# A change to a kernel

A Trainium2 kernel in Tile for eight cores. Each change is traced through the code before it is run; then its result is given, and at the end why.

## The inputs

From the reference program:

~~~python
D_MODEL = 2048
BATCH = 1
SEQ = 256
DEPTH = 2
CHUNK = 64
QB = 128
HEAD_DIM = 64
A_HEADS = 16
A_KV_HEADS = 4
WINDOW = 128
WINDOW_CHUNKS = WINDOW // CHUNK
B_HEADS = 16
KV_RANK = 256
IDX_HEADS = 8
IDX_DIM = 64
TOPK_MAX = 256
C_HEADS = 16
C_HEAD_DIM = 128
NUM_BUCKETS = 32
MAX_DISTANCE = 128
D_FF = 5632
CONV_W = 3
EPS = 1e-6
N_EVEN = (DEPTH + 1) // 2
N_ODD = DEPTH // 2
EVEN_SPLITS = (A_HEADS * HEAD_DIM, A_KV_HEADS * HEAD_DIM, A_KV_HEADS * HEAD_DIM,
               B_HEADS * HEAD_DIM, KV_RANK, IDX_HEADS * IDX_DIM, IDX_DIM, IDX_HEADS)
EVEN_IN = sum(EVEN_SPLITS)
MIX_WIDTH_EVEN = (A_HEADS + B_HEADS) * HEAD_DIM
MIX_WIDTH_ODD = C_HEADS * C_HEAD_DIM
kernel_name = 'hybrid_chunk_causal_swa_dsa_stickbreak_convffn'
_drawn_inputs = setup_float32
def setup_float32(seed: int = 0) -> dict:
    key = jax.random.key(0)
    ks = jax.random.split(key, 21)
    D = D_MODEL
    def nrm(k, shape, scale):
        return jax.random.normal(k, shape, jnp.float32) * scale
    return {
        'x': nrm(ks[0], (BATCH, SEQ, D), 1.0),
        'c': nrm(ks[1], (BATCH, D), 1.0),
        'rel_bias': nrm(ks[2], (NUM_BUCKETS, A_HEADS + B_HEADS), 0.5),
        'ada_w': nrm(ks[3], (DEPTH, D, 6 * D), D ** -0.5),
        'ada_b': nrm(ks[4], (DEPTH, 6 * D), 0.02),
        'norm_mix_g': 1.0 + nrm(ks[5], (DEPTH, D), 0.02),
        'norm_ffn_g': 1.0 + nrm(ks[6], (DEPTH, D), 0.02),
        'ev_w_in': nrm(ks[7], (N_EVEN, D, EVEN_IN), D ** -0.5),
        'ev_kv_norm_g': 1.0 + nrm(ks[8], (N_EVEN, KV_RANK), 0.02),
        'ev_w_uk': nrm(ks[9], (N_EVEN, B_HEADS, HEAD_DIM, KV_RANK), KV_RANK ** -0.5),
        'ev_w_uv': nrm(ks[10], (N_EVEN, B_HEADS, KV_RANK, HEAD_DIM), KV_RANK ** -0.5),
        'ev_sinks': nrm(ks[11], (N_EVEN, A_HEADS), 0.5),
        'ev_w_out': nrm(ks[12], (N_EVEN, MIX_WIDTH_EVEN, D), MIX_WIDTH_EVEN ** -0.5),
        'od_w_in': nrm(ks[13], (N_ODD, D, 3 * MIX_WIDTH_ODD), D ** -0.5),
        'od_w_out': nrm(ks[14], (N_ODD, MIX_WIDTH_ODD, D), MIX_WIDTH_ODD ** -0.5),
        'ffn_w_up': nrm(ks[15], (DEPTH, D, 2 * D_FF), D ** -0.5),
        'ffn_conv_w': nrm(ks[16], (DEPTH, CONV_W, 2 * D_FF), CONV_W ** -0.5),
        'ffn_conv_b': nrm(ks[17], (DEPTH, 2 * D_FF), 0.02),
        'ffn_w_down': nrm(ks[18], (DEPTH, D_FF, D), D_FF ** -0.5),
        'final_g': 1.0 + nrm(ks[19], (D,), 0.02),
    }
def setup_float32(seed=0):
    import zlib
    import numpy as np
    out = dict(_drawn_inputs(seed))
    spreads = {}
    factors = {'norm_mix_g': 3.079,
     'norm_ffn_g': 3.011,
     'ev_kv_norm_g': 8.0,
     'ev_sinks': 64.0,
     'ffn_conv_b': 3.607,
     'final_g': 8.296}
    for name, (base, spread) in spreads.items():
        noise = np.random.default_rng([zlib.crc32(name.encode()), seed]).standard_normal(out[name].shape)
        drawn = base * np.exp(spread * noise) if base else spread * noise
        out[name] = __import__('jax').numpy.asarray(drawn.astype(out[name].dtype))
    for name, factor in factors.items():
        out[name] = (out[name] * factor).astype(out[name].dtype)
    return out
def setup_inputs():
    return {k: jnp.asarray(v).astype(jnp.bfloat16) for k, v in setup_float32(0).items()}
~~~

## The kernel

This version passes the check below. Parts that the changes do not touch are left out, as marked.

~~~python
import numpy as np
import ml_dtypes
from concourse import mybir, masks
import concourse.bass as bass
BF, F32, F16 = mybir.dt.bfloat16, mybir.dt.float32, mybir.dt.float16
AF = mybir.ActivationFunctionType
OP = mybir.AluOpType
# ... lines 8 to 13 stand in the diff
_BUCKETS = [b for b, n in _RUNS for _ in range(n)]
def input_shard_spec():
# ... lines 16 to 23 left out
def _tables():
# ... lines 25 to 29 left out
    dmask = np.where(k[:, None] < k[None, :], 0.0, NEG)
    ones = np.ones((128, 128))
    tab = np.concatenate([ident, anti, nlow, strict, dmask, ones, -ones], axis=1)
    onehot = np.zeros((32, 384))
# ... lines 34 to 40 stand in the diff
    nc = tc.nc
    V, S, T, G, SP = nc.vector, nc.scalar, nc.tensor, nc.gpsimd, nc.sync
# ... lines 43 to 45 left out
    tab_d, onehot_d, valid_d, sel_d = [nc.inline_tensor(a, name=n) for a, n in ((tab_np, "tab_d"), (onehot_np, "onehot_d"), (valid_np, "valid_d"), (sel_np, "sel_d"))]
    from contextlib import ExitStack
    with ExitStack() as es:
        P = es.enter_context(tc.sbuf_pool(name="p", bufs=1))
        W = es.enter_context(tc.sbuf_pool(name="w", bufs=1))
        A = es.enter_context(tc.sbuf_pool(name="a", bufs=2))
        PS = es.enter_context(tc.psum_pool(name="ps", bufs=1))
# ... lines 53 to 58 stand in the diff
            return PS.tile([128, n], dt, name="ps_" + tag, tag=tag, bufs=bufs)
        def pss():
            return ps(tag="st", bufs=2)
        def psa(dt=F32):
            return ps(dt=dt, tag="at", bufs=2)
# ... lines 64 to 66 left out
        def wdma(dst, src):
            d = SP.dma_start(out=dst, in_=src)
            if len(recent) >= 2:
                tc.add_manual_dep(d.ins, recent[-2].ins.name,
                                  mybir.DependencyInfo(mybir.DependencyClass.Sync, mybir.DependencyReason.DATA),
# ... lines 72 to 94 stand in the diff
            for i in range(2):
                t = w4([128, 8, 256], f"ada{l}{j}{i}")
                wdma(t[:], ada_v[:, l, 8 * i:8 * i + 8, j, bass.ds(pid * 256, 256)])
                ts.append(t)
            return ts
        ada_t = {}
# ... lines 101 to 109 stand in the diff
        kvg = pid // 2
        w_kv = w4([128, 16, 128], "w_kv")
        w_qa = w4([128, 16, 128], "w_qa")
        w_qb = w4([128, 16, 128], "w_qb")
        wdma(w_qa[:], win[:, :, bass.ds(pid * 128, 128)])
# ... lines 115 to 137 stand in the diff
        for t in range(2):
            SP.dma_start(out=uv[:, t], in_=ins["ev_w_uv"][0].rearrange("h (t p) d -> p t h d", p=128)[:, t])
        cvr = pt([16, 768], BF, "cvr")
        cw_v = ins["ffn_conv_w"].rearrange("l t (g f) -> (l t g) f", g=2)
        cb_v = ins["ffn_conv_b"].rearrange("l (g f) -> (l g) f", g=2)
        SP.dma_start(out=cvr[0:12, 0:704], in_=cw_v[:, bass.ds(pid * 704, 704)])
        SP.dma_start(out=cvr[12:16, 0:704], in_=cb_v[:, bass.ds(pid * 704, 704)])
        def load_out(name, src):
            v = src.rearrange("(k p) f -> p k f", p=128)
            ts = []
            for i in range(2):
                t = w4([128, 8, 256], f"{name}{i}")
                wdma(t[:], v[:, 8 * i:8 * i + 8])
                ts.append(t)
            return ts
# ... lines 153 to 172 stand in the diff
        ada_t[0, 2] = load_ada(0, 2)
        w_out0 = load_out("wo", ins["ev_w_out"][0])
# ... lines 175 to 179 left out
        identh = pt([128, 128], F16, "identh")
        V.tensor_copy(identh[:], ident)
        identf = pt([128, 128], F32, "identf")
# ... lines 183 to 188 stand in the diff
        V.memset(epst[:], EPS)
        def stt(out_, in0, scalar, in1, op0, op1):
            V.scalar_tensor_tensor(out=out_, in0=in0, scalar=scalar, in1=in1, op0=op0, op1=op1)
        HM = pt([128, 8, 2, 256], F16, "HM")
        HL = pt([128, 8, 2, 256], BF, "HL")
# ... lines 194 to 207 stand in the diff
            sem = cc.sems[used[0]]
            used[0] += 1
            cc.remote_dma_broadcast_einops(dst, src, remote_sem=sem, **kw)
            cc.wait_inc(sem, 16, acquire=[dst])
        x = pt([128, 2, 256], F32, "x")
        pst = ps(dt=BF)
        for ft in range(2):
# ... lines 215 to 217 left out
        cols = pt([128, 2, 18], F32, "cols")
        pst = ps(dt=BF)
        for ft in range(2):
# ... lines 221 to 225 left out
        V.tensor_scalar(out=t1[:], in0=cf[:], scalar1=-80.0, scalar2=None, op0=OP.max)
# ... lines 227 to 229 left out
        V.tensor_tensor(out=cf[:], in0=cf[:], in1=t1[:], op=OP.mult)
# ... lines 231 to 234 left out
        V.tensor_tensor(out=cact[:, :, 1], in0=pc[:, 0:16], in1=cact[:, :, 0], op=OP.subtract)
        mods = pt([128, 12, 2], F32, "mods")
        gsc = pt([128, 4, 2], F32, "gsc")
        def mod(l, j):
            ts = ada_t[l, j]
            pm = pss()
            for ft in range(2):
                for k in range(16):
                    T.matmul(pm[:, 2 * ft:2 * ft + 2], ts[k // 8][:, k % 8, ft * 128:ft * 128 + 128], cact[:, k],
                             start=(k == 0), stop=(k == 15))
            m = mods[:, l * 6 + j]
            V.tensor_reduce(out=m, in_=pm[:, 0:4].rearrange("p (a b) -> p a b", b=2), axis=AX.X, op=OP.add)
            V.tensor_tensor(out=m, in0=m, in1=cols[:, :, l * 6 + j], op=OP.add)
            if j in (1, 4):
                n = (12 if j == 1 else 14) + l
# ... lines 250 to 296 stand in the diff
        V.tensor_copy(ubf[:], pst[0:4, 0:384])
        u_d = tc.dram_tile([4, 384], BF, name="u_d")
        S.dma_start(out=u_d[:], in_=ubf[:])
        BT = pt([128, 4, 256], BF, "BT")
        ud = u_d[:]
        S.dma_start(out=BT[:], in_=bass.AP(ud.tensor, ud.offset, [[1, 128], [384, 4], [1, 256]]))
# ... lines 303 to 307 left out
        V.tensor_scalar(out=nsink[:], in0=sinkf[:], scalar1=-1.0, scalar2=None, op0=OP.mult)
        ukT = pt([128, 2, 128], BF, "ukT")
# ... lines 310 to 326 left out
        KA = [pt([128, 256], F16, f"KA{h}") for h in range(2)]
        KB = [pt([128, 256], F16, f"KB{h}") for h in range(2)]
        for h in range(2):
            V.memset(KA[h][64 * (1 - h):64 * (1 - h) + 64], 0.0)
            V.memset(KB[h][64 * (1 - h):64 * (1 - h) + 64], 0.0)
        VA = pt([128, 2, 192], F16, "VA")
# ... lines 333 to 440 stand in the diff
            nm = at([128, 2], F32, "nm")
            V.tensor_reduce(out=nm[:], in_=sv, axis=AX.X, op=OP.max, negate=True)
            if not dsa:
                V.tensor_tensor(out=nm[:], in0=nm[:], in1=nsink[:], op=OP.min)
            pr = at([128, 2, 256], F16, "pr")
            den = at([128, 2], F32, "den")
            for h in range(2):
                S.activation(pr[:, h, 0:nk], sv[:, h], AF.Exp, bias=nm[:, h:h + 1], accum_out=den[:, h:h + 1])
            if not dsa:
                es_ = at([128, 2], F32, "es")
                V.tensor_tensor(out=es_[:], in0=nm[:], in1=sinkf[:], op=OP.add)
                S.activation(es_[:], es_[:], AF.Exp)
                V.tensor_tensor(out=den[:], in0=den[:], in1=es_[:], op=OP.add)
# ... lines 454 to 459 stand in the diff
                    c = (h * nkt + kt) * 128
                    T.transpose(ptp[:, c:c + 128], pr[:, h, 128 * kt:128 * kt + 128], identh[:])
            pT = at([128, 4, 128], F16, "pT")
            V.tensor_copy(pT[:, 0:2 * nkt].rearrange("p a b -> p (a b)"), ptp[:, 0:2 * nk])
            po = pss()
            n = 0
            for h in range(2):
                for kt in range(nkt):
# ... lines 468 to 482 stand in the diff
            for ft in range(2):
                for k in range(16):
                    R, t = (k % 8, k // 8) if l == 0 else (k // 2, k % 2)
                    T.matmul(p[:, 128 * ft:128 * ft + 128], w[k // 8][:, k % 8, 128 * ft:128 * ft + 128], OBv[hb][:, R, t],
                             start=(k == 0), stop=(k == 15))
# ... lines 488 to 496 stand in the diff
            def conv(p, acc, cs, hbv):
                if hbv == 0:
                    S.activation(acc, p[:, 0:128], AF.Identity, scale=cs[2], bias=cs[3])
# ... lines 500 to 505 left out
            def gate(dst, g, v, np_):
                t = at([128, 128], F32, "gt")
                V.tensor_scalar(out=t[0:np_], in0=g, scalar1=-80.0, scalar2=None, op0=OP.max)
                S.activation(t[0:np_], t[0:np_], AF.Exp, scale=-1.0)
                S.activation(t[0:np_], t[0:np_], AF.Ln, bias=1.0)
# ... lines 511 to 531 stand in the diff
            acc1 = at([128, 128], F32, "acc1")
            V.tensor_copy(acc1[0:64], acc[64:128])
            gate(mid[hb][0:64, 5], acc[0:64], acc1[0:64], 64)
        def ffn_down(l, hb, c, dn):
            pay = at([128, 8, 128], BF, "pay")
            for q in range(2):
                p = ps()
# ... lines 539 to 545 stand in the diff
                    S.activation(dst, p[:], AF.Copy)
                else:
                    V.tensor_copy(dst, p[:])
            bcast(FR[:, hb, c], pay[:], rearrange="R p S f -> S p R f")
        def ffn_sum(l, hb, c):
            sl = slice(128 * hb, 128 * hb + 128)
# ... lines 552 to 558 left out
        def l1_proj(hb, wq, wk, wv):
            sl = slice(128 * hb, 128 * hb + 128)
            QT[hb] = at([128, 2, 128], F16, "QT")
            pq = ps()
            for h in range(2):
                for k in range(16):
                    T.matmul(pq[:, 128 * h:128 * h + 128], wq[k // 8][:, k % 8, 128 * h:128 * h + 128], hk(HM, k, sl),
                             start=(k == 0), stop=(k == 15))
            S.activation(QT[hb][:].rearrange("p a b -> p (a b)"), pq[:, 0:256], AF.Copy, scale=128.0 ** -0.5)
            pk = ps()
            for h in range(2):
                for k in range(16):
                    T.matmul(pk[:, 128 * h:128 * h + 128], wk[k // 8][:, k % 8, 128 * h:128 * h + 128], hk(HM, k, sl),
                             start=(k == 0), stop=(k == 15))
            V.tensor_copy(KT[:, :, sl], pk[:, 0:256].rearrange("p (a b) -> p a b", a=2))
            pv = ps()
# ... lines 575 to 581 stand in the diff
            for kt in range(nkt):
                for h in range(2):
# ... lines 584 to 587 left out
            S.activation(e[:, 0:n], e[:, 0:n], AF.Exp, scale=-1.0)
            S.activation(e[:, 0:n], e[:, 0:n], AF.Ln, bias=1.0)
            sp = at([128, 4, 128], F16, "sp")
# ... lines 591 to 596 stand in the diff
                    c = (2 * kt + h) * 128
                    o = pa[:, c:c + 128]
# ... lines 599 to 607 left out
            for h in range(2):
                for kt in range(nkt):
                    T.matmul(po[:, 128 * h:128 * h + 128], VC[:, kt, 128 * h:128 * h + 128], a[:, 2 * kt + h],
# ... lines 611 to 617 stand in the diff
            S.activation(sq[:], x[:, :, sl], AF.Square)
            p = pss()
            for ft in range(2):
# ... lines 621 to 632 left out
        def final_out(hb):
            s = at([128, 1], F32, "fs")
            V.tensor_reduce(out=s[:], in_=FS[:, hb].rearrange("p r o -> p (r o)"), axis=AX.X, op=OP.add)
            S.activation(s[:], s[:], AF.Ln, bias=epst[:], scale=1.0 / 2048)
            S.activation(s[:], s[:], AF.Exp, scale=-0.5)
# ... lines 638 to 676 stand in the diff
        od = []
        for j in range(3):
            ts = []
# ... lines 680 to 685 left out
        w_out1 = load_out("wo1", ins["od_w_out"][0])
        ada_t[1, 4] = load_ada(1, 4)
        ada_t[1, 3] = load_ada(1, 3)
# ... lines 689 to 711 stand in the diff
~~~

## The check

Each version is built for the chip and then run in the instruction-level simulator with its race detector on. The run must end, and the outputs must be finite and agree with the reference within bounds. A version can fail by a data race, a semaphore race, a deadlock, NaN or inf, wrong values, a read of memory that it has not written, or a refusal by the build. The simulator fills memory that was never written with NaN and refuses most reads of bytes that still belong to an earlier tile. Tile gives a tile its slot at its first write; tiles of one tag take their slots in the order in which the code first writes them, while other ready work may be reordered; a deadlock over slots is found when the kernel is built.

## Change 1, to the kernel above

~~~diff
--- before.py
+++ after.py
@@ -8,6 +8,7 @@
 AX = mybir.AxisListType
 ET = mybir.EngineType
 EPS = 1e-6
+W4 = 18
 NEG = -1e30
 _RUNS = [(15, 165),
          (14, 27), (13, 18), (12, 14), (11, 9), (10, 7), (9, 4), (8, 4), (7, 1), (6, 1), (5, 1), (4, 1), (3, 1), (2, 1), (1, 1), (0, 1), (17, 1), (18, 1), (19, 1), (20, 1), (21, 1), (22, 1), (23, 1), (24, 4), (25, 4), (26, 7), (27, 9), (28, 14), (29, 18), (30, 27), (31, 38)]
@@ -34,7 +35,15 @@
     onehot[np.array(_BUCKETS), np.arange(384)] = 1.0
     ch = np.arange(256) // 64
     valid = np.where(ch[None, :] <= ch[:, None], 0.0, NEG).astype(np.float32)
-    sel = np.tile(np.eye(16), (8, 1)).astype(np.float32)
+    sel = np.tile(np.eye(32), (4, 1))
+    pick = np.zeros((4, 2, 16, 2, 2, 8))
+    for h in range(4):
+        for b in range(2):
+            for g in range(2):
+                pick[h, b, :, g, b, 4 * g + h] = 8.0 ** -1.5
+    spread = np.zeros((128, 128))
+    spread[:16] = np.tile(np.eye(16), (1, 8))
+    sel = np.ascontiguousarray(np.concatenate([sel, pick.reshape(128, 32), spread], axis=1)).astype(np.float32)
     bf = lambda a: np.ascontiguousarray(a).astype(ml_dtypes.bfloat16)
     return bf(tab), bf(onehot), np.ascontiguousarray(valid), sel
 def kernel(tc, ins, outs):
@@ -53,6 +62,16 @@
         def pt(shape, dt, name):
             return P.tile(shape, dt, name=name)
         def at(shape, dt, name, bufs=2):
+            size = (4 if dt == F32 else 2) * int(np.prod(shape[1:]))
+            for lim, n in ((512, 8), (1024, 8), (2048, 5)):
+                if size <= lim and size > lim // 8:
+                    t = A.tile([128, lim // 4], F32, name=name, tag=f"t{lim}", bufs=n)[0:shape[0]]
+                    if dt != F32:
+                        t = t.bitcast(dt)
+                    t = t[:, 0:int(np.prod(shape[1:]))]
+                    if len(shape) == 3:
+                        t = t.rearrange("p (a b) -> p a b", a=shape[1])
+                    return t
             return A.tile(shape, dt, name=name, tag=name, bufs=bufs)
         def ps(dt=F32, tag="mm", bufs=4, n=None):
             n = n or (512 if dt == F32 else 1024)
@@ -72,23 +91,23 @@
                                   reason="limit the loads in flight")
             recent.append(d)
         def w4(shape, name):
-            return W.tile(shape, BF, name=name, tag="w4", bufs=10)
-        def w5(name):
-            return W.tile([128, 4, 704], BF, name=name, tag="w5", bufs=8)
+            return W.tile(shape, BF, name=name, tag="w4", bufs=W4)
+        def w7(name):
+            return W.tile([128, 8, 448], BF, name=name, tag="w7", bufs=4)
         pid = SP.partition_id()
         c16 = pt([16, 128], BF, "c16")
-        SP.dma_start(out=c16[:], in_=ins["c"][0].rearrange("(k p) -> k p", p=128))
         xin = pt([128, 2, 256], BF, "xin")
         SP.dma_start(out=xin[:], in_=ins["x"][0].rearrange("(t p) f -> p t f", p=128))
         tab = pt([128, 7, 128], BF, "tab")
-        SP.dma_start(out=tab[:], in_=tab_d[:].rearrange("p (n f) -> p n f", f=128))
+        SP.dma_start(out=tab[:, 0], in_=tab_d[:, 0:128])
+        SP.dma_start(out=c16[:], in_=ins["c"][0].rearrange("(k p) -> k p", p=128))
         ident, anti, nlow, strict, dmask, ones, nones = [tab[:, i] for i in range(7)]
         rows = pt([18, 256], BF, "rows")
         SP.dma_start(out=rows[0:12], in_=ins["ada_b"].rearrange("l (j f) -> (l j) f", j=6)[:, bass.ds(pid * 256, 256)])
-        SP.dma_start(out=rows[12:14], in_=ins["norm_mix_g"][:, :])
-        SP.dma_start(out=rows[14:16], in_=ins["norm_ffn_g"][:, :])
-        SP.dma_start(out=rows[16:17], in_=ins["final_g"].rearrange("(o f) -> o f", o=1))
-        SP.dma_start(out=rows[17:18], in_=ins["ev_kv_norm_g"][:, :])
+        S.dma_start(out=rows[12:14], in_=ins["norm_mix_g"][:, :])
+        S.dma_start(out=rows[14:16], in_=ins["norm_ffn_g"][:, :])
+        S.dma_start(out=rows[16:17], in_=ins["final_g"].rearrange("(o f) -> o f", o=1))
+        S.dma_start(out=rows[17:18], in_=ins["ev_kv_norm_g"][:, :])
         ada_v = ins["ada_w"].rearrange("l (k p) (j f) -> p l k j f", p=128, j=6)
         def load_ada(l, j):
             ts = []
@@ -101,9 +120,8 @@
         for j in (1, 0):
             ada_t[0, j] = load_ada(0, j)
         win = ins["ev_w_in"][0].rearrange("(k p) f -> p k f", p=128)
-        w_idx = pt([128, 16, 136], BF, "w_idx")
-        wdma(w_idx[:, :, 0:64], win[:, :, bass.ds(pid * 64 + 2816, 64)])
-        wdma(w_idx[:, :, 64:136], win[:, :, 3328:3400])
+        w_ix = pt([128, 2, 584], BF, "w_ix")
+        wdma(w_ix[:], ins["ev_w_in"][0][bass.ds(pid * 256, 256), 2816:3400].rearrange("(k p) f -> p k f", p=128))
         w_cl = [w4([128, 8, 256], f"w_cl{i}") for i in range(2)]
         for i in range(2):
             wdma(w_cl[i][:], win[:, 8 * i:8 * i + 8, 2560:2816])
@@ -115,23 +133,21 @@
         wdma(w_kv[:, :, 0:64], win[:, :, bass.ds(kvg * 64 + 1024, 64)])
         wdma(w_kv[:, :, 64:128], win[:, :, bass.ds(kvg * 64 + 1280, 64)])
         wdma(w_qb[:], win[:, :, bass.ds(pid * 128 + 1536, 128)])
+        wdma(tab[:, 1:7], tab_d[:, 128:896].rearrange("p (n f) -> p n f", f=128))
         rb = pt([32, 4], BF, "rb")
         oneh = pt([32, 384], BF, "oneh")
-        sel = pt([128, 16], F32, "sel")
-        valid = pt([16, 2, 256], F32, "valid")
-        oh8 = pt([128, 8], F32, "oh8")
+        selt = pt([128, 192], F32, "selt")
+        sel, pick, spread = selt[:, 0:32], selt[:, 32:64].rearrange("p (g c) -> p g c", g=2), selt[0:16, 64:192]
+        valid = pt([32, 256], F32, "valid")
         sinks = pt([128, 2], BF, "sinks")
-        oh_np = np.ascontiguousarray(np.broadcast_to(np.eye(8, dtype=np.float32)[:, None, :], (8, 128, 8)))
-        oh_d = nc.inline_tensor(oh_np, name="oh_d")
         with nc.allow_non_contiguous_dma(reason="small columns"):
             SP.dma_start(out=rb[:, 0:2], in_=ins["rel_bias"][:, bass.ds(pid * 2, 2)])
             SP.dma_start(out=rb[:, 2:4], in_=ins["rel_bias"][:, bass.ds(pid * 2 + 16, 2)])
             SP.dma_start(out=sinks[:], in_=ins["ev_sinks"][:, :].broadcast_to([128, 2]))
         SP.dma_start(out=oneh[:], in_=onehot_d[:])
-        SP.dma_start(out=sel[:], in_=sel_d[:])
+        SP.dma_start(out=selt[:], in_=sel_d[:])
         for hb in range(2):
-            SP.dma_start(out=valid[:, hb], in_=valid_d[bass.ds(pid * 16 + hb * 128, 16), :])
-        SP.dma_start(out=oh8[:], in_=oh_d[bass.ds(pid, 1)].rearrange("o p f -> (o p) f"))
+            SP.dma_start(out=valid[16 * hb:16 * hb + 16], in_=valid_d[bass.ds(pid * 16 + hb * 128, 16), :])
         uk = pt([128, 256], BF, "uk")
         SP.dma_start(out=uk[:], in_=ins["ev_w_uk"][0].rearrange("h d r -> (h d) r"))
         uv = pt([128, 2, 2, 64], BF, "uv")
@@ -153,20 +169,24 @@
         up_v = ins["ffn_w_up"].rearrange("l (k p) (g f) -> p l k g f", p=128, g=2)
         def load_up(l):
             ts = {}
-            for kc in range(4):
+            for i in range(2):
+                c0, cn_ = ((0, 256), (256, 448))[i]
                 for g in range(2):
-                    t = w5(f"up{l}{kc}{g}")
-                    wdma(t[:], up_v[:, l, 4 * kc:4 * kc + 4, g, bass.ds(pid * 704, 704)])
-                    ts[kc, g] = t
+                    for kc in range(2):
+                        n = f"up{l}{i}{g}{kc}"
+                        t = w4([128, 8, 256], n) if i == 0 else w7(n)
+                        wdma(t[:], up_v[:, l, 8 * kc:8 * kc + 8, g, bass.ds(pid * 704 + c0, cn_)])
+                        ts[i, g, kc] = t
             return ts
-        dn5 = [pt([128, 2048], BF, f"dn5{l}") for l in range(2)]
-        for l in range(2):
-            G.memset(dn5[l][64:128], 0.0)
+        def up_w(up, g, k, c0, n):
+            i = 0 if c0 < 256 else 1
+            c0 -= 256 * i
+            return up[i, g, k // 8][:, k % 8, c0:c0 + n]
         def load_down(l):
             ts = []
             for k in range(6):
                 n = 128 if k < 5 else 64
-                t = w4([128, 2048], f"dn{l}{k}") if k < 5 else dn5[l]
+                t = w4([128, 2048], f"dn{l}{k}")
                 wdma(t[0:n], ins["ffn_w_down"][l, 128 * k:128 * k + n])
                 ts.append(t)
             return ts
@@ -183,6 +203,8 @@
         V.tensor_copy(identf[:], ident)
         ones8 = pt([8, 128], F32, "ones8")
         V.memset(ones8[:], 1.0)
+        onesb = pt([128, 1], BF, "onesb")
+        V.memset(onesb[:], 1.0)
         ones1 = pt([128, 1], F32, "ones1")
         V.memset(ones1[:], 1.0)
         epst = pt([128, 1], F32, "epst")
@@ -194,14 +216,16 @@
         HF = pt([128, 8, 2, 256], F16, "HF")
         FR = HL[:].rearrange("p a b f -> p (a b f)").rearrange("p (h c R f) -> p h c R f", h=2, c=2, R=8)
         FIN = HM[:].rearrange("p a b f -> p (a b f)").bitcast(BF).rearrange("p (h R f) -> p h R f", h=2, R=8)
-        SSQ = pt([8, 10, 128], F32, "SSQ")
-        QI = pt([64, 2, 8, 16], F32, "QI")
-        WI = pt([128, 2, 1], F32, "WI")
+        SSQ = pt([8, 4, 128], F32, "SSQ")
+        WIP = pt([16, 8, 2, 8], F32, "WIP")
         MK = pt([128, 2, 256], BF, "MK")
         FS = pt([128, 2, 8, 1], F32, "FS")
-        OBv = [pt([128, 8, 2, 128], F16, f"O{h}") for h in range(2)]
+        OB = pt([128, 2, 8, 2, 128], F16, "OB")
+        OBv = [OB[:, h] for h in range(2)]
+        QIP = OB[0:64].rearrange("p a b c d -> p (a b c d)").bitcast(F32).rearrange("p (R h b q) -> p R h b q", R=8, h=8, b=2)
+        KIP = HL[0:64].rearrange("p a b f -> p (a b f)").bitcast(F32).rearrange("p (R k) -> p R k", R=8)
         groups = [list(range(8))]
-        shared = [HM[:], HL[:], HF[:], OBv[0][:], OBv[1][:], SSQ[:], QI[:], WI[:], MK[:], FS[:]]
+        shared = [HM[:], HL[:], HF[:], OB[:], SSQ[:], WIP[:], MK[:], FS[:]]
         cc = es.enter_context(tc.collective(replica_groups=groups, shared_outs=shared, sems=44))
         used = [0]
         def bcast(dst, src, **kw):
@@ -250,47 +274,77 @@
                 stt(gsc[:, 2 * l + j // 4], m, 1.0, cols[:, :, n], OP.add, OP.mult)
         def M(l, j, ft):
             return mods[:, l * 6 + j, ft:ft + 1]
-        ssq_n = [0]
-        def norm_ssq(hb):
-            sl = slice(128 * hb, 128 * hb + 128)
-            i = ssq_n[0]
-            ssq_n[0] += 1
-            sq = at([128, 2, 128], F32 if i < 2 else BF, "hf" if i < 2 else "sq")
-            S.activation(sq[:], x[:, :, sl], AF.Square)
+        def norm_ssq(hb, slot, full=False):
+            n = 256 if full else 128
+            sl = slice(128 * hb, 128 * hb + n)
+            dt = F32 if full else BF
+            sq = at([128, 2, n], dt, "sq")
+            S.activation(sq, x[:, :, sl], AF.Square)
             p = pss()
             for ft in range(2):
-                T.matmul(p[0:1, 0:128], ones1[:] if i < 2 else ones[:, 0:1], sq[:, ft], start=(ft == 0), stop=(ft == 1))
-            r = at([1, 128], F32, "ssqrow")
-            V.tensor_copy(r[:], p[0:1, 0:128])
-            bcast(SSQ[:, i], r[:], repeat="R p f -> S (R p) f")
-            return i
-        def norm_h(i, l, which, hb, dst, lo=False):
+                T.matmul(p[0:1, 0:n], ones1[:] if full else onesb[:], sq[:, ft], start=(ft == 0), stop=(ft == 1))
+            r = at([1, n], F32, "ssqrow")
+            V.tensor_copy(r, p[0:1, 0:n])
+            dst = SSQ[:, slot:slot + n // 128].rearrange("p a b -> p (a b)")
+            bcast(dst, r, repeat="R p f -> S (R p) f")
+            return dst
+        def rstd_bc(src, n):
+            p = pss()
+            T.matmul(p[:, 0:n], ones8[:], src, start=True, stop=True)
+            rs = at([128, n], F32, "rs")
+            S.activation(rs, p[:, 0:n], AF.Ln, bias=epst[:], scale=1.0 / 2048)
+            S.activation(rs, rs, AF.Exp, scale=-0.5)
+            return rs
+        def norm_h(src, l, which, hb, dst):
             sl = slice(128 * hb, 128 * hb + 128)
-            p = pss()
-            T.matmul(p[:, 0:128], ones8[:], SSQ[:, i], start=True, stop=True)
-            rs = at([128, 128], F32, "rs")
-            S.activation(rs[:], p[:, 0:128], AF.Ln, bias=epst[:], scale=1.0 / 2048)
-            S.activation(rs[:], rs[:], AF.Exp, scale=-0.5)
+            rs = rstd_bc(src, 128)
             hf = at([128, 2, 128], F32, "hf")
             hi = at([128, 2, 128], F16, "hi")
             for ft in range(2):
-                stt(hf[:, ft], x[:, ft, sl], gsc[:, 2 * l + which, ft:ft + 1], rs[:], OP.mult, OP.mult)
-                if lo:
-                    V.tensor_scalar(out=hf[:, ft], in0=hf[:, ft], scalar1=M(l, 3 * which, ft), scalar2=None, op0=OP.add)
-                    V.tensor_copy(hi[:, ft], hf[:, ft])
-                else:
-                    V.tensor_scalar(out=hi[:, ft], in0=hf[:, ft], scalar1=M(l, 3 * which, ft), scalar2=None, op0=OP.add)
-            bcast(dst[:, :, :, sl], hi[:], repeat="R p t f -> S p R t f")
-            if lo:
-                lot = at([128, 2, 128], BF, "lo")
-                V.tensor_tensor(out=lot[:], in0=hf[:], in1=hi[:], op=OP.subtract)
-                bcast(HL[:, :, :, sl], lot[:], repeat="R p t f -> S p R t f")
+                stt(hf[:, ft], x[:, ft, sl], gsc[:, 2 * l + which, ft:ft + 1], rs, OP.mult, OP.mult)
+                S.activation(hi[:, ft], hf[:, ft], AF.Identity, bias=M(l, 3 * which, ft))
+            bcast(dst[:, :, :, sl], hi, repeat="R p t f -> S p R t f")
+        src = norm_ssq(0, 0, full=True)
+        rs0 = rstd_bc(src, 256)
         mod(0, 1)
         mod(0, 0)
-        i0 = norm_ssq(0)
-        i1 = norm_ssq(1)
-        norm_h(i0, 0, 0, 0, HM, lo=True)
-        norm_h(i1, 0, 0, 1, HM, lo=True)
+        hf0 = at([128, 2, 256], F32, "hf0")
+        hi0 = at([128, 2, 256], F16, "hi0")
+        lo0 = at([128, 2, 256], F16, "lo0")
+        for ft in range(2):
+            stt(hf0[:, ft], x[:, ft], gsc[:, 0, ft:ft + 1], rs0, OP.mult, OP.mult)
+            S.activation(hi0[:, ft], hf0[:, ft], AF.Identity, bias=M(0, 0, ft))
+            stt(lo0[:, ft], hf0[:, ft], M(0, 0, ft), hi0[:, ft], OP.add, OP.subtract)
+        bcast(HM[:], hi0, repeat="R p t f -> S p R t f")
+        qip = [W.tile([128, 2048], BF, name=f"qip{b}", tag="w4", bufs=W4)[0:64].bitcast(F32).rearrange("p (h q) -> p h q", h=8)
+               for b in range(2)]
+        for pr2 in range(2):
+            p = ps()
+            for i in range(2):
+                for n in range(4):
+                    c = 128 * (2 * pr2 + i)
+                    T.matmul(p[:, 256 * i:256 * i + 256], w_ix[:, n // 2, c:c + 128], (hi0, lo0)[n % 2][:, n // 2],
+                             start=(n == 0), stop=(n == 3))
+            for b in range(2):
+                pv = p[:].rearrange("p (i b q) -> p i b q", i=2, b=2)[:, :, b]
+                dv = qip[b][:, 4 * pr2:4 * pr2 + 4].rearrange("p (i o) q -> p i o q", o=2)
+                S.activation(dv[:, :, 0], pv[0:64], AF.Copy)
+                V.tensor_copy(dv[:, :, 1], pv[64:128])
+        p = ps()
+        for n in range(4):
+            T.matmul(p[0:64, 0:256], w_ix[:, n // 2, 512:576], (hi0, lo0)[n % 2][:, n // 2], start=(n == 0), stop=(n == 3))
+        for b in range(2):
+            for n in range(4):
+                T.matmul(p[:, 256 + 8 * b:264 + 8 * b], (hi0, lo0)[n % 2][:, n // 2, 128 * b:128 * b + 128], w_ix[:, n // 2, 576:584],
+                         start=(n == 0), stop=(n == 3))
+        kip = at([64, 256], F32, "kip")
+        V.tensor_copy(kip, p[0:64, 0:256])
+        wip = at([128, 2, 8], F32, "wip")
+        V.tensor_copy(wip[:].rearrange("p a b -> p (a b)"), p[:, 256:272])
+        for b in range(2):
+            bcast(QIP[:, :, :, b], qip[b], rearrange="R d h (S q) -> S d R h q")
+        bcast(KIP, kip, repeat="R d k -> S d R k")
+        bcast(WIP[:], wip[:], rearrange="R (S q) b h -> S q R b h")
         pst = ps()
         T.matmul(pst[0:4, 0:384], rb[:], oneh[:], start=True, stop=True)
         ubf = pt([4, 384], BF, "ubf")
@@ -333,108 +387,112 @@
         VB = pt([128, 2, 192], F16, "VB")
         V.memset(VA[:], 0.0)
         V.memset(VB[:], 0.0)
-        kiT = pt([64, 256], F32, "kiT")
         cn = pt([128, 2, 256], F16, "cn")
-        qa = [None, None]
-        qb = [None, None]
+        qa = pt([128, 256], F16, "qa")
+        qb = pt([128, 256], F16, "qb")
+        kvgc = cols[:, :, 17]
+        ALL = slice(0, 256)
+        st = {}
         def hk(H, k, sl):
             return H[:, k // 2, k % 2, sl]
-        def l0_index_send(hb):
-            sl = slice(128 * hb, 128 * hb + 128)
-            p = ps()
+        def l0_scores():
+            QIs = at([64, 256], F32, "QIs")
+            V.tensor_reduce(out=QIs, in_=QIP.rearrange("p R h b q -> p (h b q) R"), axis=AX.X, op=OP.add)
+            pk = pss()
+            for R in range(8):
+                T.matmul(pk[0:64, 0:256], identf[0:64, 0:64], KIP[:, R], start=(R == 0), stop=(R == 7))
+            KIs = at([64, 256], F32, "KIs")
+            S.activation(KIs, pk[0:64, 0:256], AF.Copy)
+            w16 = at([16, 16], F32, "w16")
+            V.tensor_reduce(out=w16[:], in_=WIP[:].rearrange("p R b h -> p (b h) R"), axis=AX.X, op=OP.add)
             pw = pss()
-            n = 0
-            for Hs in (HM, HL):
-                for k in range(16):
-                    T.matmul(p[:, 0:128], w_idx[:, k, 0:128], hk(Hs, k, sl), start=(n == 0), stop=(n == 31))
-                    n += 1
-            n = 0
-            for Hs in (HM, HL):
-                for k in range(16):
-                    T.matmul(pw[:, 0:8], hk(Hs, k, sl), w_idx[:, k, 128:136], start=(n == 0), stop=(n == 31))
-                    n += 1
-            qiT = at([64, 128], F32, "qiT")
-            S.activation(qiT[:], p[0:64, 0:128], AF.Copy)
-            V.tensor_copy(kiT[:, sl], p[64:128, 0:128])
-            bcast(QI[:, hb], qiT[:], rearrange="R d (S q) -> S d R q")
-            wt = at([128, 8], F32, "wt")
-            wc = at([128, 1], F32, "wc")
-            V.tensor_tensor(out=wt[:], in0=pw[:, 0:8], in1=oh8[:], op=OP.mult)
-            V.tensor_reduce(out=wc[:], in_=wt[:], axis=AX.X, op=OP.add)
-            V.tensor_scalar(out=wc[:], in0=wc[:], scalar1=8.0 ** -1.5, scalar2=None, op0=OP.mult)
-            bcast(WI[:, hb], wc[:], rearrange="R (S q) o -> S (R q) o")
-        def l0_topk(hb):
-            nk = 128 * (hb + 1)
+            T.matmul(pw[:, 0:16], spread, w16[:], start=True, stop=True)
+            we = at([128, 2, 16], F32, "we")
+            for g in range(2):
+                V.tensor_tensor(out=we[:, g], in0=pw[:, 0:16], in1=pick[:, g], op=OP.mult)
+            wv = at([128, 2], F32, "wv")
+            V.tensor_reduce(out=wv[:], in_=we[:], axis=AX.X, op=OP.add)
             p = psa()
-            T.matmul(p[:, 0:nk], QI[:, hb].rearrange("d r q -> d (r q)"), kiT[:, 0:nk], start=True, stop=True)
-            r = at([128, 256], F32, "ridx")
-            V.tensor_scalar(out=r[:, 0:nk], in0=p[:, 0:nk], scalar1=0.0, scalar2=WI[:, hb], op0=OP.max, op1=OP.mult)
+            for g in range(2):
+                T.matmul(p[:, 256 * g:256 * g + 256], QIs[:, 128 * g:128 * g + 128], KIs, start=True, stop=True)
+            r = at([128, 2, 256], F32, "ridx")
+            for g in range(2):
+                V.tensor_scalar(out=r[:, g], in0=p[:, 256 * g:256 * g + 256], scalar1=0.0, scalar2=wv[:, g:g + 1], op0=OP.max, op1=OP.mult)
+            st["r"] = r
+        def l0_topk():
+            r = st["r"]
             p2 = psa()
-            T.matmul(p2[0:16, 0:nk], sel[:], r[:, 0:nk], start=True, stop=True)
-            sc = at([16, 256], F32, "sc")
-            V.tensor_tensor(out=sc[:, 0:nk], in0=p2[0:16, 0:nk], in1=valid[:, hb, 0:nk], op=OP.add)
+            for g in range(2):
+                T.matmul(p2[0:32, 0:256], sel, r[:, g], start=(g == 0), stop=(g == 1))
+            sc = at([32, 256], F32, "sc")
+            V.tensor_tensor(out=sc, in0=p2[0:32, 0:256], in1=valid[:], op=OP.add)
             for i in range(8):
-                m8 = at([16, 8], F32, "m8")
-                V.max(out=m8[:], in_=sc[:, 0:nk])
-                V.match_replace(out=sc[:, 0:nk], in_to_replace=m8[:], in_values=sc[:, 0:nk], imm_value=-3e38)
-            V.tensor_scalar(out=sc[:, 0:nk], in0=sc[:, 0:nk], scalar1=-2e38, scalar2=NEG, op0=OP.is_gt, op1=OP.mult)
-            mb = at([16, 256], BF, "mb")
-            V.tensor_tensor(out=mb[:, 0:nk], in0=sc[:, 0:nk], in1=valid[:, hb, 0:nk], op=OP.add)
-            bcast(MK[:, hb, 0:nk], mb[:, 0:nk], repeat="R p f -> S (R p) f")
-        def l0_proj(hb):
-            sl = slice(128 * hb, 128 * hb + 128)
+                m8 = at([32, 8], F32, "m8")
+                V.max(out=m8[:], in_=sc)
+                V.match_replace(out=sc, in_to_replace=m8[:], in_values=sc, imm_value=-3e38)
+            V.tensor_scalar(out=sc, in0=sc, scalar1=-2e38, scalar2=NEG, op0=OP.is_gt, op1=OP.mult)
+            mb = at([32, 256], BF, "mb")
+            V.tensor_tensor(out=mb, in0=sc, in1=valid[:], op=OP.add)
+            bcast(MK[:, 0, 0:128], mb[0:16, 0:128], repeat="R p f -> S (R p) f")
+            bcast(MK[:, 1], mb[16:32], repeat="R p f -> S (R p) f")
+        def l0_proj_c():
             pcl = ps()
             for rt in range(2):
                 for k in range(16):
-                    T.matmul(pcl[:, 128 * rt:128 * rt + 128], w_cl[k // 8][:, k % 8, 128 * rt:128 * rt + 128], hk(HM, k, sl),
+                    T.matmul(pcl[:, 256 * rt:256 * rt + 256], w_cl[k // 8][:, k % 8, 128 * rt:128 * rt + 128], hk(HM, k, ALL),
                              start=(k == 0), stop=(k == 15))
-            craw = at([128, 2, 128], F32, "craw")
-            V.tensor_copy(craw[:].rearrange("p a b -> p (a b)"), pcl[:, 0:256])
-            csq = at([128, 2, 128], BF, "csq")
-            S.activation(csq[:], craw[:], AF.Square)
+            craw = at([128, 2, 256], F32, "craw")
+            csq = at([128, 2, 256], BF, "csq")
+            V.tensor_copy(craw.rearrange("p a b -> p (a b)"), pcl[:])
+            S.activation(csq, craw, AF.Square)
+            st["craw"], st["csq"] = craw, csq
+        def l0_proj_a():
             pq = ps()
             for k in range(16):
-                T.matmul(pq[:, 0:128], w_qa[:, k], hk(HM, k, sl), start=(k == 0), stop=(k == 15))
+                T.matmul(pq[:, 0:256], w_qa[:, k], hk(HM, k, ALL), start=(k == 0), stop=(k == 15))
+            S.activation(qa[:], pq[:, 0:256], AF.Copy, scale=0.125)
             for k in range(16):
-                T.matmul(pq[:, 128:256], w_kv[:, k], hk(HM, k, sl), start=(k == 0), stop=(k == 15))
-            qa[hb] = at([128, 128], F16, "qa")
-            S.activation(qa[hb][:], pq[:, 0:128], AF.Copy, scale=0.125)
-            V.tensor_copy(KA[0][0:64, sl], pq[0:64, 128:256])
-            V.tensor_copy(KA[1][64:128, sl], pq[0:64, 128:256])
-            kv = at([128, 128], F16, "kvt")
-            S.activation(kv[:], pq[:, 128:256], AF.Copy)
+                T.matmul(pq[:, 256:512], w_kv[:, k], hk(HM, k, ALL), start=(k == 0), stop=(k == 15))
+            kv = at([128, 256], F16, "kvt")
+            V.tensor_copy(kv, pq[:, 256:512])
+            S.activation(KA[0][0:64, :], pq[0:64, 256:512], AF.Copy)
+            S.activation(KA[1][64:128, :], pq[0:64, 256:512], AF.Copy)
             pv = psa(F16)
-            T.transpose(pv[:, 0:128], kv[:], identh[:])
-            V.tensor_copy(VA[:, hb, 64:128], pv[:, 64:128])
+            for b in range(2):
+                T.transpose(pv[:, 128 * b:128 * b + 128], kv[:, 128 * b:128 * b + 128], identh[:])
+            V.tensor_copy(VA[:, :, 64:128], pv[:, 0:256].rearrange("p (b f) -> p b f", b=2)[:, :, 64:128])
+        def l0_proj_b():
+            craw, csq = st["craw"], st["csq"]
             p = pss()
             for rt in range(2):
-                T.matmul(p[:, 0:128], ones, csq[:, rt], start=(rt == 0), stop=(rt == 1))
-            rs = at([128, 128], F32, "crs")
-            S.activation(rs[:], p[:, 0:128], AF.Ln, bias=epst[:], scale=1.0 / 256)
-            S.activation(rs[:], rs[:], AF.Exp, scale=-0.5)
+                T.matmul(p[:, 0:256], ones, csq[:, rt], start=(rt == 0), stop=(rt == 1))
+            rs = at([128, 256], F32, "crs")
+            S.activation(rs, p[:, 0:256], AF.Ln, bias=epst[:], scale=1.0 / 256)
+            S.activation(rs, rs, AF.Exp, scale=-0.5)
             for rt in range(2):
-                stt(cn[:, rt, sl], craw[:, rt], kvgc[:, rt:rt + 1], rs[:], OP.mult, OP.mult)
+                stt(cn[:, rt], craw[:, rt], kvgc[:, rt:rt + 1], rs, OP.mult, OP.mult)
             pq = ps()
             for k in range(16):
-                T.matmul(pq[:, 0:128], w_qb[:, k], hk(HM, k, sl), start=(k == 0), stop=(k == 15))
-            qb[hb] = at([128, 128], F16, "qb")
-            S.activation(qb[hb][:], pq[:, 0:128], AF.Copy, scale=0.125)
+                T.matmul(pq[:, 0:256], w_qb[:, k], hk(HM, k, ALL), start=(k == 0), stop=(k == 15))
+            S.activation(qb[:], pq[:, 0:256], AF.Copy, scale=0.125)
             pk = ps()
             for rt in range(2):
-                T.matmul(pk[:, 0:128], ukT[:, rt], cn[:, rt, sl], start=(rt == 0), stop=(rt == 1))
-            for rt in range(2):
-                T.matmul(pk[:, 128:256], cn[:, rt, sl], uv[:, rt].rearrange("p h d -> p (h d)"), start=(rt == 0), stop=(rt == 1))
-            for h in range(2):
-                V.tensor_copy(KB[h][64 * h:64 * h + 64, sl], pk[64 * h:64 * h + 64, 0:128])
-                S.activation(VB[:, hb, 128 * h:128 * h + 64], pk[:, 128 + 64 * h:192 + 64 * h], AF.Copy)
+                T.matmul(pk[:, 0:256], ukT[:, rt], cn[:, rt], start=(rt == 0), stop=(rt == 1))
+            for b in range(2):
+                for rt in range(2):
+                    T.matmul(pk[:, 256 + 128 * b:384 + 128 * b], cn[:, rt, 128 * b:128 * b + 128], uv[:, rt].rearrange("p h d -> p (h d)"),
+                             start=(rt == 0), stop=(rt == 1))
+            for h in range(2):
+                V.tensor_copy(KB[h][64 * h:64 * h + 64, :], pk[64 * h:64 * h + 64, 0:256])
+                S.activation(VB[:, :, 128 * h:128 * h + 64],
+                             pk[:, 256:512].rearrange("p (b f) -> p b f", b=2)[:, :, 64 * h:64 * h + 64], AF.Copy)
         opay = [None, None]
-        def attend(hb, q, K, Vp, vcols, bt, dsa, slot):
-            nkt = hb + 1
-            nk = 128 * nkt
+        def attend_s(hb, q, K, bt, dsa):
+            nk = 128 * (hb + 1)
             sco = psa()
             sv = sco[:, 0:2 * nk].rearrange("p (h k) -> p h k", h=2)
             for h in range(2):
-                T.matmul(sv[:, h], q[:], K[h][:, 0:nk], start=True, stop=False)
+                T.matmul(sv[:, h], q[:, 128 * hb:128 * hb + 128], K[h][:, 0:nk], start=True, stop=False)
                 if dsa:
                     T.matmul(sv[:, h], ident, MK[:, hb, 0:nk], start=False, stop=False)
                 T.matmul(sv[:, h], anti, BT[:, bt + h, 256 - nk:256], start=False, stop=True)
@@ -454,6 +512,10 @@
             V.reciprocal(out=den[:], in_=den[:])
             for h in range(2):
                 V.tensor_scalar(out=pr[:, h, 0:nk], in0=pr[:, h, 0:nk], scalar1=den[:, h:h + 1], scalar2=None, op0=OP.mult)
+            return pr
+        def attend_o(hb, pr, Vp, vcols, slot):
+            nkt = hb + 1
+            nk = 128 * nkt
             ptp = psa(F16)
             for h in range(2):
                 for kt in range(nkt):
@@ -468,15 +530,11 @@
                     T.matmul(po[:, 0:128], Vp[:, kt, vcols[h]:vcols[h] + 128], pT[:, h * nkt + kt],
                              start=(n == 0), stop=(n == 2 * nkt - 1))
                     n += 1
+            if slot == 0:
+                opay[hb] = at([128, 2, 128], F16, "opay")
             S.activation(opay[hb][:, slot], po[:, 0:128], AF.Copy)
-        def l0_swa(hb):
-            opay[hb] = at([128, 2, 128], F16, "opay")
-            attend(hb, qa[hb], KA, VA, (64, 0), 0, False, 0)
-        def l0_dsa(hb):
-            attend(hb, qb[hb], KB, VB, (0, 64), 2, True, 1)
-            bcast(OBv[hb][:], opay[hb][:], repeat="R p t f -> S p R t f")
-        kvgc = pt([128, 2], F32, "kvgc")
-        V.tensor_copy(kvgc[:], cols[:, :, 17])
+            if slot == 1:
+                bcast(OBv[hb], opay[hb], repeat="R p t f -> S p R t f")
         def mix_out(l, hb, w):
             sl = slice(128 * hb, 128 * hb + 128)
             p = ps()
@@ -488,9 +546,7 @@
             for ft in range(2):
                 stt(x[:, ft, sl], p[:, 128 * ft:128 * ft + 128], M(l, 2, ft), x[:, ft, sl], OP.mult, OP.add)
         mid = [pt([128, 6, 128], F16, f"mid{h}") for h in range(2)]
-        for h in range(2):
-            V.memset(mid[h][64:128, 5], 0.0)
-        def ffn_up(l, hb, up):
+        def ffn_up(l, hb, up, js):
             lo = 0 if hb == 0 else 126
             n = 128 if hb == 0 else 130
             off = n - 128
@@ -511,21 +567,23 @@
                 S.activation(t[0:np_], t[0:np_], AF.Exp, scale=-1.0)
                 V.tensor_tensor(out=v, in0=g, in1=v, op=OP.mult)
                 V.tensor_tensor(out=dst, in0=t[0:np_], in1=v, op=OP.mult)
-            for j in range(5):
+            for j in [j for j in js if j < 5]:
                 accs = []
                 for g in range(2):
-                    p = ps()
+                    p = ps() if g == 0 else psa()
                     for k in range(16):
-                        T.matmul(p[:, 0:n], up[k // 4, g][:, k % 4, 128 * j:128 * j + 128], hk(HF, k, slice(lo, lo + n)),
+                        T.matmul(p[:, 0:n], up_w(up, g, k, 128 * j, 128), hk(HF, k, slice(lo, lo + n)),
                                  start=(k == 0), stop=(k == 15))
                     acc = at([128, 128], F32, f"acc{g}")
                     conv(p, acc[:], conv_cols(l, j, g), hb)
                     accs.append(acc)
                 gate(mid[hb][:, j], accs[0][:], accs[1][:], 128)
+            if 5 not in js:
+                return
             p = ps()
             for k in range(16):
                 for g in range(2):
-                    T.matmul(p[64 * g:64 * g + 64, 0:n], up[k // 4, g][:, k % 4, 640:704], hk(HF, k, slice(lo, lo + n)),
+                    T.matmul(p[64 * g:64 * g + 64, 0:n], up_w(up, g, k, 640, 64), hk(HF, k, slice(lo, lo + n)),
                              start=(k == 0), stop=(k == 15))
             acc = at([128, 128], F32, "acc0")
             conv(p, acc[:], conv_cols(l, 5, 0), hb)
@@ -539,7 +597,8 @@
                 for s in range(4):
                     f = (2 * (4 * q + s) + c) * 128
                     for k in range(6):
-                        T.matmul(p[:, 128 * s:128 * s + 128], dn[k][:, f:f + 128], mid[hb][:, k],
+                        m = 128 if k < 5 else 64
+                        T.matmul(p[:, 128 * s:128 * s + 128], dn[k][0:m, f:f + 128], mid[hb][0:m, k],
                                  start=(k == 0), stop=(k == 5))
                 dst = pay[:, 4 * q:4 * q + 4].rearrange("p a b -> p (a b)")
                 if q == 0:
@@ -575,7 +634,7 @@
             for k in range(16):
                 T.matmul(pv[:, 0:256], hk(HM, k, sl), wv[k // 8][:, k % 8], start=(k == 0), stop=(k == 15))
             V.tensor_copy(VC[:, hb], pv[:, 0:256])
-        def l1_attn(hb):
+        def l1_s(hb):
             nkt = hb + 1
             n = 2 * nkt * 128
             pz = psa()
@@ -591,6 +650,11 @@
             stt(sp[:, 0:2 * nkt].rearrange("p a b -> p (a b)"), pz[:, 0:n], 0.0, e[:, 0:n], OP.max, OP.add)
             for h in range(2):
                 V.tensor_tensor(out=sp[:, 2 * hb + h], in0=sp[:, 2 * hb + h], in1=strict, op=OP.mult)
+            st["sp", hb] = sp
+        def l1_o(hb):
+            nkt = hb + 1
+            n = 2 * nkt * 128
+            sp = st["sp", hb]
             pa = psa()
             for kt in range(nkt):
                 for h in range(2):
@@ -611,7 +675,7 @@
                              start=(kt == 0), stop=(kt == nkt - 1))
             op_ = at([128, 2, 128], F16, "opay")
             V.tensor_copy(op_[:].rearrange("p a b -> p (a b)"), po[:, 0:256])
-            bcast(OBv[hb][:], op_[:], repeat="R p t f -> S p R t f")
+            bcast(OBv[hb], op_[:], repeat="R p t f -> S p R t f")
         def final_send(hb):
             sl = slice(128 * hb, 128 * hb + 128)
             sq = at([128, 2, 128], BF, "sq")
@@ -638,39 +702,43 @@
             o = w4([128, 2048], f"o{hb}")
             V.tensor_scalar(out=o[:], in0=FIN[:, hb].rearrange("p r f -> p (r f)"), scalar1=s[:], scalar2=None, op0=OP.mult)
             SP.dma_start(out=out[0, 128 * hb:128 * hb + 128, :], in_=o[:])
-        l0_index_send(0)
-        l0_index_send(1)
-        l0_proj(0)
-        l0_swa(0)
-        l0_topk(0)
-        l0_topk(1)
-        l0_proj(1)
+        l0_proj_c()
+        l0_scores()
+        l0_proj_a()
+        l0_topk()
+        pa0 = attend_s(0, qa, KA, 0, False)
+        pa1 = attend_s(1, qa, KA, 0, False)
+        l0_proj_b()
+        attend_o(0, pa0, VA, (64, 0), 0)
+        attend_o(1, pa1, VA, (64, 0), 0)
         mod(0, 2)
-        l0_swa(1)
-        l0_dsa(0)
+        pb0 = attend_s(0, qb, KB, 2, True)
+        pb1 = attend_s(1, qb, KB, 2, True)
+        attend_o(0, pb0, VB, (0, 64), 1)
+        attend_o(1, pb1, VB, (0, 64), 1)
         mod(0, 4)
         mod(0, 3)
-        l0_dsa(1)
-        mod(0, 5)
         def layer_tail(l, w_out, up, dn, after):
-            mix_out(l, 0, w_out)
-            i0 = norm_ssq(0)
-            mix_out(l, 1, w_out)
-            norm_h(i0, l, 1, 0, HF)
-            i1 = norm_ssq(1)
-            norm_h(i1, l, 1, 1, HF)
-            ffn_up(l, 0, up)
+            ffn_up(l, 0, up, range(6))
+            ffn_up(l, 1, up, range(0, 3))
             ffn_down(l, 0, 0, dn)
             ffn_down(l, 0, 1, dn)
-            ffn_up(l, 1, up)
+            mod(l, 5)
+            ffn_up(l, 1, up, range(3, 6))
             ffn_sum(l, 0, 0)
             ffn_sum(l, 0, 1)
+            after(0)
             ffn_down(l, 1, 0, dn)
-            after(0)
             ffn_down(l, 1, 1, dn)
             ffn_sum(l, 1, 0)
             ffn_sum(l, 1, 1)
             after(1)
+        mix_out(0, 0, w_out0)
+        s0 = norm_ssq(0, 2)
+        mix_out(0, 1, w_out0)
+        norm_h(s0, 0, 1, 0, HF)
+        s1 = norm_ssq(1, 3)
+        norm_h(s1, 0, 1, 1, HF)
         for j in (1, 0):
             ada_t[1, j] = load_ada(1, j)
         odv = ins["od_w_in"][0].rearrange("(k p) (j f) -> p k j f", p=128, j=3)
@@ -689,23 +757,28 @@
         up1 = load_up(1)
         ada_t[1, 5] = load_ada(1, 5)
         dn1 = load_down(1)
-        idx = {}
         def to_l1(hb):
             if hb == 0:
                 mod(1, 1)
                 mod(1, 0)
-            idx[hb] = norm_ssq(hb)
+            s_ = norm_ssq(hb, hb)
+            norm_h(s_, 1, 0, hb, HM)
         layer_tail(0, w_out0, up0, dn0, to_l1)
-        norm_h(idx[0], 1, 0, 0, HM)
-        norm_h(idx[1], 1, 0, 1, HM)
         l1_proj(0, *od)
-        l1_attn(0)
-        l1_proj(1, *od)
-        l1_attn(1)
+        l1_s(0)
         mod(1, 2)
+        l1_o(0)
         mod(1, 4)
         mod(1, 3)
-        mod(1, 5)
+        l1_proj(1, *od)
+        l1_s(1)
+        mix_out(1, 0, w_out1)
+        s0 = norm_ssq(0, 2)
+        l1_o(1)
+        norm_h(s0, 1, 1, 0, HF)
+        mix_out(1, 1, w_out1)
+        s1 = norm_ssq(1, 3)
+        norm_h(s1, 1, 1, 1, HF)
         layer_tail(1, w_out1, up1, dn1, final_send)
         final_out(0)
         final_out(1)
~~~

### Trace

1. Hunks, in order.
 - `W4 = 18`. `sel` becomes a 128x192 table.
 - `at` pools mid-size tiles into `t512` (8 slots), `t1024` (8) and `t2048` (5).
 - `w4` goes from 10 to 18 slots. `w5` (8) becomes `w7` (4).
 - Small loads move queue.
 - `w_idx` becomes `w_ix`, and `valid` is stacked to 32 rows.
 - `load_up` now uses four `w4` and four `w7` tiles. `load_down` uses six `w4`.
 - `onesb` is new, SSQ has 4 slots, and `QIP`/`KIP` are views of OB/HL.
 - The norm is rewritten. Index partials go through `qip`, which are `w4` tiles, then `kip` and `wip`.
 - Scores, top-k, projections and attention are split. FFN takes `js`, the K=64 tail is cut, and the main order changes.

2. `at`. `[128,2,256]` F32 is 2048 bytes, so `t2048`; `[1,256]` F32 is 1024; `[128,2,8]` F32 is 64, not above 512//8, so it keeps its own tag. Bitcast, slice and rearrange give the requested shape. F16 `[128,2,256]` views 256 words as 512 halves, which fits.

3. Index algebra. Does each rank hold the right rows? `w_ix` takes rows `pid*256..+256` as two blocks, and `hi0`/`lo0` hold the same 256 features. The partial products are then summed over R. QIs column is h*32+b*16+q, so group g has partition h'*32+b*16+q. `sel = np.tile(np.eye(32), (4, 1))` sums over h'. `pick[h,b,:,g,b,4*g+h]` selects column b*8+4g+h, which matches `"p R b h -> p (b h) R"`. `spread` copies row m%16. The values close.

4. Views. QIP needs 8*8*2*16*4 = 8192 bytes per partition; OB has 2*8*2*128*2 = 8192. KIP is 8*256*4 = 8192, equal to HL. Can a peer overwrite QIP early by `bcast(OBv[hb], opay[hb], ...)`? That payload includes slot 1, which reads MK from every rank, and a rank sends MK only after its own QIs reduction. The MK dependency closes it. FR on HL comes later still.

5. PSUM operands. `V.tensor_tensor(out=we[:, g], in0=pw[:, 0:16], in1=pick[:, g])` has one PSUM input, which is legal. In the `kip`/`wip` bank, three start/stop groups run one after the other on disjoint columns. A later start clears bits, not data, as the Trainium skill's PSUM page says, and finished sums stay.

6. Tail rows. `dn[k][0:m, ...]` and `mid[hb][0:m, k]` with m = 64 at k = 5 avoid the unwritten rows 64..127, so the removed memsets are not missed. `up_w`: column 128 gives i=0; 256 gives i=1, c0=0; 640 gives c0=384, and 384+64 = 448 fits.

7. Semaphores. Before the first layer tail: ssq 1, HM 1, qip 2, kip 1, wip 1, MK 2, OB 2, ssq 2, norm 2, total 14. Each tail adds 4 down sends; with the layer-1 sends and the final sends the count stays below `sems=44`.

8. `w4` slots. First writes go in code order. Printed loads ahead of `qip`: ada(0,1) two, ada(0,0) two, `w_cl` two, `w_kv`, `w_qa`, `w_qb` (9), ada(0,2) two (11), `w_out0` two (13). Layer 0 also needs ada(0,4), ada(0,3), ada(0,5), `up0` and `dn0`. They are assigned in no printed line. Exactly five lines (175 to 179) are left out after `w_out0`, and layer 1 prints the same sequence after `w_out1`. Their text is not shown, so their place is an inference from the names used later.

9. With those five there, the count is 13 + 2 + 2 + 4 (`up0`, i=0) + 2 + 6 (`dn0`) = 29. So `qip[0]` is the 30th first write and `qip[1]` the 31st. With 18 slots, the 30th needs 12 earlier tiles released and the 31st needs 13.

10. What can be released without `qip`? `mod(0, 1)` and `mod(0, 0)` free 4. `l0_proj_c` needs only HM and frees `w_cl`, if the scheduler hoists it: 6. `l0_proj_a` and the `w_qb` matmuls could free three more: 9. `mod(0, 2)` would free two: 11. Its `pss()` tile follows `pk` and `pw` of `l0_scores`, so even that is doubtful. `w_out0` is read by `mix_out(0, 0, w_out0)`, which reads OBv; OBv is filled after `pb0`, which reads MK, which needs `l0_topk`, which needs QIP, which is sent from `qip`. So `w_out0` cannot be released first.

11. ada(0,4) and ada(0,3)? `mod(0, 4)` stands after `attend_o(0, pb0, ...)`, and its `st` tile must follow that call's `po`, which waits on MK. They stay held. `mod(0, 5)` stands inside `layer_tail`, and `up0` and `dn0` wait on HF and mid. So at most 11 releases are available against 12 needed. `qip[0]` waits on a slot that only work behind `qip` can free: a cycle on every schedule.

12. Does the old order show this risk? There `w4` held only loads until the final `o`, so each slot waited only on earlier consumers. `qip` is the first compute tile in that tag placed in the middle of the chain, so the hazard is new.

13. If the omitted loads stood after `qip`, the count would be 15 and would fit. This is the one place where the finding leans on the unseen lines.

14. Other tags. `t2048`: `sq`, `hf0`, `craw`, `ridx`, `pay` and `e`, each released after its last read. `t1024`: `pa0`, `pa1`, `pb0`, `pb1` and the `pT` tiles fit in 8. `t512`: two `opay` are held with short-lived tiles beside them. `w7`: four for `up0`, and `up1` reuses them after layer 0. In `mm`, the two index banks, the `kip` bank and `pst` take four slots. None of these closes a cycle of its own.

15. SBUF space. `w4`+`w7` are 73728+28672 = 102400 bytes against 40960+45056 = 86016 for the old pools; `w_idx`, `dn5` and many per-name tags go. The total cannot be formed from the printed lines.

16. Weighing. The arithmetic, views, semaphores and operands close. The slot count of `w4` does not: 29 loads ahead of `qip`, 18 slots, at most 11 releases. The forecast is a deadlock over slots found when the kernel is built, with the doubt resting on where the unprinted loads stand.

Verdict before the run: it deadlocks (chance of passing: 36 in 100).

### Result

The version deadlocked.

~~~text
concourse.bass_interp.DeadlockException: Deadlock detected!
Tile dn01_203 (needed by I-204, InstDMACopy from kernel.py::87) is waiting for a slot of tag 'w4' of pool 'w' (bufs=18); all of that tag's slots are held by ada020_165, ada021_167, ada030_177, ada031_179, ada040_173, ada041_175, ada050_197, ada051_199, dn00_201, up0000_181, up0001_183, up0010_185, up0011_187, w_kv_137, w_qa_138, w_qb_139, wo0_169, wo1_171.
If the tiles on a line above must be live at the same time, raise bufs= for their tag or give some of them another tag.
Core 0, ins I-206, InstDMACopy from kernel.py::87 deadlocked waiting for instruction I-204, InstDMACopy from kernel.py::87 to start in instruction I-206
Core 0, ins I-208, InstDMACopy from kernel.py::87 deadlocked waiting for instruction I-204, InstDMACopy from kernel.py::87 to complete in instruction I-208
Core 0, ins I-370, InstActivation from kernel.py::331 deadlocked waiting for instruction I-212, InstDMACopy from kernel.py::87 to start in instruction I-370
Core 0, ins I-371, InstTensorCopy from kernel.py::332 deadlocked waiting for instruction I-370, InstActivation from kernel.py::331 to complete in instruction I-371
Core 0, ins I-371, InstTensorCopy from kernel.py::332 deadlocked waiting for instruction I-212, InstDMACopy from kernels/t
~~~

## Trying a fix

Steps 9 to 11 found this. The message lists 18 holders; six earlier tiles (ada(0,1), ada(0,0), w_cl) are gone, so dn01 is the 25th first write. I-370, the `qip` activation, stands behind I-212, likely the last dn0 load. The repair tried here slots `qip` before those loads.

~~~diff
--- before.py
+++ after.py
@@ -191,4 +191,8 @@
                 ts.append(t)
             return ts
+        qip = [W.tile([128, 2048], BF, name=f"qip{b}", tag="w4", bufs=W4)[0:64].bitcast(F32).rearrange("p (h q) -> p h q", h=8)
+               for b in range(2)]
+        for b in range(2):
+            G.memset(qip[b], 0.0)
         ada_t[0, 2] = load_ada(0, 2)
         w_out0 = load_out("wo", ins["ev_w_out"][0])
@@ -317,6 +321,4 @@
             stt(lo0[:, ft], hf0[:, ft], M(0, 0, ft), hi0[:, ft], OP.add, OP.subtract)
         bcast(HM[:], hi0, repeat="R p t f -> S p R t f")
-        qip = [W.tile([128, 2048], BF, name=f"qip{b}", tag="w4", bufs=W4)[0:64].bitcast(F32).rearrange("p (h q) -> p h q", h=8)
-               for b in range(2)]
         for pr2 in range(2):
             p = ps()
~~~

The memsets make `qip` the 10th and 11th first writes of `w4`, inside the 18 slots, so the index chain no longer waits for a load. Later loads wait for releases that lie ahead of them in the chain. No byte of SBUF is added, and the index copies overwrite every memset word that is sent. The doubt is a second fault in the rewritten order or values, which the deadlock kept from being seen. Chance of passing: 70 in 100.

The patched version passed the check.

The run confirms that writing `qip` as the 10th and 11th `w4` tiles cures the deadlock and that it hid no second fault that the check can see; the patched version was not run on a chip. It gives up two slots that prefetch loads could hold until the sends, and adds two memsets on Pool. "the index chain no longer waits for a load" is too wide: its matmuls still read `w_ix`, which is loaded.

## Why change 1 failed

The rule comes from the check's text: tiles of one tag take their slots at their first write, in code order. A compute tile in the tag of the weight loads therefore waits for every load written before it, and those loads wait in turn for releases. Here six tiles were released where `qip[0]` needed twelve, and at least one of the six releases still lacking could come only from work behind the index result itself.

Before the change, `w4` held only loads and the final `o`, whose first write comes after all the others. No tile computed in the middle of the chain had to wait for a slot behind the loads, and that version passed the check.

On a chip. The build stops while the instructions are being ordered, so no program exists and nothing reaches a chip.

The trace in hindsight. Steps 8 to 11 decided it, and they hold: the count of 29 loads ahead of `qip` against 18 slots. Steps 8, 9 and 13 rested on left-out lines; the names in the message settle that `ada04`, `ada03`, `up0`, `ada05` and at least `dn00` and `dn01` precede `qip`, and that the 15-tile case does not hold. The bound in step 10 of at most 11 releases was not reached: `w_kv`, `w_qa`, `w_qb` and both `ada02` tiles, counted there as possible, stayed held, and why is not shown. Step 11 placed the wait at `qip[0]`; the message names `dn01` as the tile starved of a slot. The space total left open in step 15 did not stop the patched version, which keeps all 18 slots.

To carry over. When a compute tile is put into the tag of a pool of prefetched weights, count the tiles first written before it against `bufs`, and check which of them can be released without that tile's own result.
